# A change to a kernel

A Trainium2 kernel in raw Bass for eight cores. Each change is traced through the code before it is run; then its result is given, and at the end why.

## The inputs

From the reference program:

~~~python
D_MODEL = 1024
BATCH = 16
SEQ = 2048
DEPTH = 2
SSD_WIDTH = D_MODEL
SSD_HEAD_DIM = 64
SSD_HEADS = SSD_WIDTH // SSD_HEAD_DIM
SSD_GROUPS = 2
SSD_STATE = 128
SSD_CONV = 4
SSD_CHUNK = 128
SSD_CONV_DIM = SSD_WIDTH + 2 * SSD_GROUPS * SSD_STATE
ATTN_HEAD_DIM = 64
ATTN_WIDTH = D_MODEL // 2
ATTN_Q_HEADS = ATTN_WIDTH // ATTN_HEAD_DIM
ATTN_KV_HEADS = 2
WINDOW = 128
CONF_WIDTH = D_MODEL // 2
CONF_KERNEL = 31
MIX_WIDTH = SSD_WIDTH + ATTN_WIDTH + CONF_WIDTH
IN_SPLITS = (MIX_WIDTH, SSD_CONV_DIM, SSD_HEADS, ATTN_Q_HEADS * ATTN_HEAD_DIM,
             ATTN_KV_HEADS * ATTN_HEAD_DIM, ATTN_KV_HEADS * ATTN_HEAD_DIM, 2 * CONF_WIDTH)
D_IN_PROJ = sum(IN_SPLITS)
EPS = 1e-5
def setup_inputs(seed: int = 0) -> dict:
    key = jax.random.key(seed)
    ks = jax.random.split(key, 20)
    f32 = jnp.float32
    nrm = lambda k, s, sc: jax.random.normal(k, s, f32) * sc
    x = jax.random.normal(ks[0], (BATCH, SEQ, D_MODEL), f32)
    norm_w = 1.0 + nrm(ks[1], (DEPTH, D_MODEL), 0.02)
    w_in = nrm(ks[2], (DEPTH, D_MODEL, D_IN_PROJ), D_MODEL ** -0.5)
    ssd_conv_w = nrm(ks[3], (DEPTH, SSD_CONV, SSD_CONV_DIM), SSD_CONV ** -0.5)
    ssd_conv_b = nrm(ks[4], (DEPTH, SSD_CONV_DIM), 0.02)
    dt0 = jnp.exp(jax.random.uniform(ks[5], (DEPTH, SSD_HEADS), f32,
                                     math.log(1e-3), math.log(1e-1)))
    ssd_dt_bias = dt0 + jnp.log(-jnp.expm1(-dt0))
    ssd_a_log = jnp.log(jax.random.uniform(ks[6], (DEPTH, SSD_HEADS), f32, 1.0, 16.0))
    ssd_d = 1.0 + nrm(ks[7], (DEPTH, SSD_HEADS), 0.1)
    ssd_norm_w = 1.0 + nrm(ks[8], (DEPTH, SSD_WIDTH), 0.02)
    attn_sinks = nrm(ks[9], (DEPTH, ATTN_Q_HEADS), 1.0)
    conf_dw_w = nrm(ks[10], (DEPTH, CONF_KERNEL, CONF_WIDTH), CONF_KERNEL ** -0.5)
    conf_dw_b = nrm(ks[11], (DEPTH, CONF_WIDTH), 0.02)
    conf_ln_w = 1.0 + nrm(ks[12], (DEPTH, CONF_WIDTH), 0.02)
    conf_ln_b = nrm(ks[13], (DEPTH, CONF_WIDTH), 0.02)
    w_out = nrm(ks[14], (DEPTH, MIX_WIDTH, D_MODEL), MIX_WIDTH ** -0.5)
    final_norm_w = 1.0 + nrm(ks[15], (D_MODEL,), 0.02)
    return {"x": x, "norm_w": norm_w, "w_in": w_in, "ssd_conv_w": ssd_conv_w,
            "ssd_conv_b": ssd_conv_b, "ssd_dt_bias": ssd_dt_bias, "ssd_a_log": ssd_a_log,
            "ssd_d": ssd_d, "ssd_norm_w": ssd_norm_w, "attn_sinks": attn_sinks,
            "conf_dw_w": conf_dw_w, "conf_dw_b": conf_dw_b, "conf_ln_w": conf_ln_w,
            "conf_ln_b": conf_ln_b, "w_out": w_out, "final_norm_w": final_norm_w}
~~~

## The kernel

This version passes the check below. Parts that the changes do not touch are left out, as marked.

~~~python
from contextlib import ExitStack
import numpy as np
import concourse.bass as bass
import concourse.mybir as mybir
from concourse.bass_utils import run_bass_kernel_spmd
F32 = mybir.dt.float32
BF16 = mybir.dt.bfloat16
AF = mybir.ActivationFunctionType
ALU = mybir.AluOpType
D_MODEL = 1024
SEQ = 2048
BATCH = 16
NCORES = 8
T = 512
NCH = 4
NSLOT = 22
SLOT = 4096
EPS = 1e-5
# ... lines 19 to 21 left out
FILL_S = [
    [["o0"], ["o1"], ["q0"], ["o2"], ["o3"], ["q1"]],
    [["o4"], ["o5"], ["q2"], ["cg0"], ["ca0"], ["yt0", "q3", "cg1"]],
    [["o6"], ["o7"], ["ca1", "cg2"], ["ca2"], ["cg3"], ["yt1", "ca3"]],
    [["zc0"], ["zc1"], ["zc2"], ["zc3"], ["za0"], ["yt2", "za1", "za2", "za3"]],
]
PRE_A = ["ht0", "ht1", "ht2", "ht3"]
FILL_A = [
    ["z0", "v0", "v1", "x0", "x1", "x2", "cv0", "k0", "c0", "x3", "c1", "pt0", "x4", "pt1", "yt3", "c2"],
    ["x5", "pv0", "cv1", "c3", "x6", "cv2", "c4", "pt2", "x7", "c5", "pt3", "x8", "cv3", "c6"],
    ["x9", "pv1", "z1", "c7", "z2", "c8", "pt4", "c9", "pt5", "lr0", "z3", "z4"],
    ["x10", "pv2", "x11", "c10", "z5", "c11", "pt6", "ct0", "ct1", "z6", "pt7", "ct2", "ct3", "z7", "pv3"],
]
FIRST_A = [
    ["v0", "v1", "k0", "x0", "x1", "x2", "c0", "x3", "c1", "x4", "c2"],
    ["x5", "c3", "x6", "c4", "x7", "c5"],
# ... lines 38 to 44 stand in the diff
PER = dict(
    h=4, hT=4, kT=2, v1=2, dtr=2, dt=7, dte=2, xin=12, xh=12, xt=12, xbcT=12, gz=8, kzh=1, vh=1, qT=4, gza=4, gzc=4,
    sig=4, cin=4, Dh=1, cvt=4, bn=8, lnl=1, lnr=1, nmr=1, cn=4, csl=4, yTc=4, R=2, lrs=9, s1=4, xs=4, Btm=4, ea=4,
    xdt=4, cbm=4, lt=8, LT=8, xdd=8, M=8, yop=4, yo=4, ydp=4, yb=12, stp=4, S=4, Sd=4, Sbf=4, xsD=4, gs=8, gsl=4, gsr=4,
    ys=8, yT=4, sc=16, mm=8, ngm=16, pex=32, es=8, den=16, psc=32, ptc=8, oT=4, xres=8, ssq=4, ssl=2,
    rstd=2, fsq=4, fsl=2, frs=2, fx=4,
)
EVICT = {"o": "xres", "za": "gza", "zc": "gzc", "cg": "sig", "ca": "cin", "q": "qT", "cv": "cvt", "yt": "yT", "ht": "hT",
         "k": "kT", "v": "dtr", "x": "xin", "c": "xbcT", "ct": "csl", "z": "gz", "pt": "ptc", "pv": "oT",
         "lr": "lrs"}
# ... lines 55 to 63 stand in the diff
        return ["kv"]
    if k == "x":
        return ["X%d" % (i // 4)]
    if k == "c":
        return ["D%d" % (i // 6)]
    if k == "z":
        return ["Z%d" % (i // 4)]
    return [k] if k in ("q", "za", "zc", "cg", "ca") else []
def cols_of(b):
    return 3072 if b[0] == "D" else 2048 if b == "M4" else SLOT
def used(ap, b):
    return V(ap, [[512, 8], [1, 272]]) if b == "kv" else ap[:, 0:cols_of(b)]
# ... lines 76 to 84 stand in the diff
        self.layers = list(layers)
        nc = self.nc = bass.Bass("TRN2", target_bir_lowering=False)
        ntok = n_sc * T
        L = nlayers_total
        dt_ = nc.dram_tensor
        self.x_d = dt_("x", [ntok, D_MODEL], F32, kind="ExternalInput").ap()
        self.wpack = dt_("wpack", [L, NSLOT, 128, SLOT], F32, kind="ExternalInput").ap()
        self.pvec = dt_("pvec", [L, 128, 44], F32, kind="ExternalInput").ap()
        self.bvec = dt_("bvec", [L, 64], F32, kind="ExternalInput").ap()
        self.cbias = dt_("cbias", [L, 128, 512], F32, kind="ExternalInput").ap()
        self.fnw_d = dt_("fnw", [1, D_MODEL], F32, kind="ExternalInput").ap()
        self.taps_d = dt_("taps", [128, 656], F32, kind="ExternalInput").ap()
        self.cmat_d = dt_("cmat", [128, 1176], F32, kind="ExternalInput").ap()
        self.y_d = dt_("y", [ntok, D_MODEL], F32, kind="ExternalOutput").ap()
        self.wbf = dt_("wbf", [L, NSLOT, 128, SLOT], BF16).ap()
        self.xmid = [dt_("xmid%d" % l, [ntok, D_MODEL], F32).ap() for l in range(L)]
        self.steps = [(sc, l) for l in self.layers for sc in range(n_sc)]
        self.N = len(self.steps)
        self._plan()
        self._alloc()
    def _plan(self):
        self.gaps, self.units = {}, []
        for n in range(-1, self.N):
            if n >= 0:
                for j in range(NCH):
                    for p in range(6):
# ... lines 111 to 124 stand in the diff
                    self.where[(u.dn, b)] = len(self.loads)
                    self.loads.append((u.dn, b))
                    self.first_unit.append(u.idx)
                self.last_unit[self.where[(u.dn, b)]] = u.idx
        self.slot_of, self.follows, self.freed, held = [], [], {}, [None] * NR
        for g in range(len(self.loads)):
            s = min(range(NR), key=lambda i: -1 if held[i] is None else self.last_unit[held[i]])
            self.slot_of.append(s)
            self.follows.append(held[s])
            if held[s] is not None:
# ... lines 135 to 137 left out
        self.casts0 = ["wa", "wb", "wc", "wd"]
        self.landed, count = [], {}
        for g in range(len(self.loads)):
            name = ("rca%d" if g in self.first else "rld%d") % self.slot_of[g]
            count[name] = count.get(name, 0) + 16
# ... lines 143 to 145 left out
        self.xluse = [("n", 0, j) for j in range(2)]
        for n in range(self.N):
            if n + 1 < self.N:
# ... lines 149 to 167 stand in the diff
    def ends(self, n):
        return self.steps[n][0] % (SEQ // T) == SEQ // T - 1 or self.steps[n][0] == self.n_sc - 1
# ... lines 170 to 173 left out
    def _alloc(self):
# ... lines 175 to 182 left out
        self.fnw = sb("fnwb", [128, D_MODEL], F32)
# ... lines 184 to 188 left out
        self.xr_all = sb("xr", [128, 4, 512], F32)
        self.xr = [self.xr_all[:, i, :] for i in range(4)]
        self.ss = sb("ss", [128, 8], F32)
        self.fs = sb("fs", [128, 8], F32)
        self.junk = sb("junk", [128, 1024], BF16)
        self.h01 = sb("h01", [128, 2, 1024], BF16)
        self.hT = sb("hT", [128, 8, T], BF16)
# ... lines 196 to 216 left out
        self.Sst = sb("S", [128, 1024], F32)
# ... lines 218 to 239 left out
        self.aH, self.aL, self.aS, self.aR = [self.xs_tm[:, 256 * i:256 * i + 256] for i in range(4)]
        self.stage = self.ybuf
# ... lines 242 to 247 stand in the diff
        self.Mst = [V(self.gza, [[1, 2048]]), V(self.gzc, [[1, 2048]]), V(self.cin, [[1, 2048]]), V(xr, [[1, 2048]]),
                    V(xr, [[1, 2048]], 2048), V(self.Pm, [[1, 2048]]), V(self.h01, [[1, 2048]]), V(xl[0], [[1, 2048]]),
                    V(xl[1], [[1, 2048]])]
    def _sems(self, stack):
        names = list(PER) + ["fu", "cst", "ini", "bvi", "cbi", "bld"]
# ... lines 253 to 259 stand in the diff
    def wait_ge(self, e, name, value):
        key = (id(e), name)
        if value > self.seen.get(key, 0):
            e.wait_ge(self.sem[name], value)
            self.seen[key] = value
    def then_inc(self, inst, name, by=1):
        inst.then_inc(self.sem[name], by)
    def at(self, name, n, k):
        return n * PER[name] + k
    def unit_done(self, e, name, dn):
        self.wait_ge(e, "fu", self.of[(name, dn)].idx + 1)
    def evicted(self, e, u):
        if u.kind == "v":
            self.wait_ge(e, "v1", self.at("v1", u.dn, u.i + 1))
        per = 2 if u.kind in ("k", "lr") else 1
        self.wait_ge(e, EVICT[u.kind], self.at(EVICT[u.kind], u.dn, per * (u.i + 1)))
# ... lines 276 to 278 left out
    def xrow(self, e, dn, j):
        if dn == 0 and j >= 2:
            self.wait_ge(e, "x0%d" % j, 16)
# ... lines 282 to 285 left out
    def kept(self, e, l, b):
        if l == self.layers[0]:
            self.wait_ge(e, "wc%d_%d" % (l, WBLK[b]), 32 if b in ("M0", "M1", "M2", "M3") else 16)
# ... lines 289 to 291 left out
    def ring_free(self, e, g):
        f = self.follows[g]
        if f is not None:
# ... lines 295 to 301 left out
    def xsrc(self, n):
        l = self.layers.index(self.steps[n][1])
        return self.x_d if l == 0 else self.xmid[l - 1]
    def rows(self, t, n, j):
        sc = self.steps[n][0]
# ... lines 307 to 313 stand in the diff
                sp.dma_start(out=used(self.wbf[l0, WBLK[b]], b), in_=used(self.ring[self.slot_of[g]], b)).then_inc(
                    self.sem["wc%d_%d" % (l0, WBLK[b])], 16)
        for g in self.freed.get(u.idx, []):
            if g not in self.first:
# ... lines 318 to 322 left out
                sp.dma_start(out=used(self.ring[s], b), in_=used(self.wbf[l, WBLK[b]], b)).then_inc(self.sem["rld%d" % s], 16)
        if u.kind == "x" and dn == 0 and 1 <= u.i <= 9:
            self.sp_M(sp, u.i - 1)
        if u.name in ("x10", "x11") and dn == 0:
            i = u.i - 10
            self.wait_ge(sp, "bld", i + 1)
            sp.dma_start(out=self.wbf[l0, WBLK["D%d" % i]][:, 0:3072], in_=self.D0[i]).then_inc(
# ... lines 330 to 345 stand in the diff
            m = n - self.n_sc
            for half in halves:
                r = m * 8 + half * 4 + j
                self.wait_ge(sp, "xst%d" % (r % 4), 16 * (r // 4 + 1))
    def sp_xr(self, sp, n, k):
        if not 0 <= n < self.N:
            return
        half, j = divmod(k, 4)
        r = n * 8 + k
        if n == 0:
            self.kept(sp, self.layers[0], "M1")
            self.kept(sp, self.layers[0], "M2")
        self.sp_mid(sp, n, j, [half])
# ... lines 359 to 364 stand in the diff
        if i >= 2:
            k2, n2, j2 = self.xluse[i - 2]
            if k2 == "n":
                self.wait_ge(sp, "h", self.at("h", n2, j2 + 1))
            else:
                self.wait_ge(sp, "fy%d" % (i % 2), 16 * self.fy_count(i - 2))
        if kind == "n":
            if n == 1:
                self.kept(sp, self.layers[0], "M3")
                self.kept(sp, self.layers[0], "M4")
            self.sp_mid(sp, n, j, [0, 1])
            src = self.xsrc(n)
        else:
            for half in range(2):
                r = n * 8 + half * 4 + j
                self.wait_ge(sp, "xst%d" % (r % 4), 16 * (r // 4 + 1))
            src = self.xmid[-1]
        sp.dma_start(out=self.xl[i % 2], in_=self.rows(src, n, j)).then_inc(self.sem["xl%d" % (i % 2)], 16)
    def fy_count(self, i):
        return sum(1 for k in range(i % 2, i + 1, 2) if self.xluse[k][0] == "f")
    def sp_rel(self, sp, n):
        self.wait_ge(sp, "cin", self.at("cin", n, 4))
        self.wait_ge(sp, "Dh", self.at("Dh", n, 0))
        for gg in range(4):
            for p in range(4):
                sp.dma_start(out=V(self.Dt[p * 32:(p + 1) * 32, gg, 8:9], [[4 * 136, 4], [1, 128]]),
                             in_=V(self.cin[gg * 32:(gg + 1) * 32, 0, p * 128:p * 128 + 1], [[T, 4], [1, 128]])).then_inc(
                                 self.sem["rel"], 16)
    def sp_M(self, sp, k):
        l0, b = self.layers[0], 13 + k // 2
        self.wait_ge(sp, "bld", 3 + k)
        sp.dma_start(out=self.wbf[l0, b][:, (k % 2) * 2048:(k % 2 + 1) * 2048], in_=self.Mst[k]).then_inc(
            self.sem["wc%d_%d" % (l0, b)], 16)
    def sp_program(self, sp):
        for j in range(2):
            self.sp_xl(sp, ("n", 0, j))
        sp.dma_start(out=self.stage, in_=self.cmat_d[:, 0:1024]).then_inc(self.sem["dcm"], 16)
        for j in range(2, 4):
            sp.dma_start(out=self.x0[j - 2], in_=self.rows(self.x_d, 0, j)).then_inc(self.sem["x0%d" % j], 16)
        for l in self.layers:
            sp.dma_start(out=self.pv[l], in_=self.pvec[l]).then_inc(self.sem["dpv%d" % l], 16)
        sp.dma_start(out=self.taps, in_=self.taps_d).then_inc(self.sem["dtap"], 16)
        for l in self.layers:
            sp.dma_start(out=self.bv[l], in_=self.bvec[l:l + 1, :].partition_broadcast(128)).then_inc(self.sem["dbv%d" % l], 16)
        sp.dma_start(out=self.stage2[:, 0:144], in_=self.cmat_d[:, 1024:1168]).then_inc(self.sem["dnm"], 16)
        sp.dma_start(out=self.scl, in_=self.cmat_d[:, 1168:1176]).then_inc(self.sem["dscl"], 16)
# ... lines 411 to 417 stand in the diff
                    for u in self.gaps.get((n, "S", j, p), []):
                        self.sp_unit(sp, u)
            for a in range(-1, NCH):
                for u in self.gaps.get((n, "A", a, 0), []):
# ... lines 422 to 428 stand in the diff
        if self.step > 0 and self.later:
            l, b, q = self.later.pop(0)
            rows = slice(32 * q, 32 * q + 32)
            pool.dma_start(out=self.wbf[l, WBLK[b]][rows], in_=self.wpack[l, WBLK[b]][rows]).then_inc(
                self.sem[self.group[(l, b)][0]], 16)
    def pool_first(self, pool, now):
        l0 = self.layers[0]
        while self.due and self.due[0][0] <= now:
# ... lines 437 to 439 left out
            pool.dma_start(out=used(self.ring[self.slot_of[g]], b), in_=used(self.wpack[l0, WBLK[b]], b)).then_inc(
                self.sem["rca%d" % self.slot_of[g]], 16)
# ... lines 442 to 448 left out
    def pool_store(self, pool, n, k):
        if not 0 <= n < self.N:
            return
        half, j = divmod(k, 4)
        r = n * 8 + k
        l = self.layers.index(self.steps[n][1])
        self.wait_ge(pool, "xres", self.at("xres", n, k + 1))
        pool.dma_start(out=self.rows(self.xmid[l], n, j)[:, half * 512:(half + 1) * 512], in_=self.xr[r % 4]).then_inc(
            self.sem["xst%d" % (r % 4)], 16)
    def pool_y(self, pool, m, j):
        i = self.xlidx[("f", m, j)]
        self.wait_ge(pool, "fx", self.at("fx", self.fin_no(m), j + 1))
        pool.dma_start(out=self.rows(self.y_d, m, j), in_=self.xl[i % 2]).then_inc(self.sem["fy%d" % (i % 2)], 16)
# ... lines 462 to 477 left out
    def pool_S(self, pool, n, j):
# ... lines 479 to 485 left out
        self.then_inc(pool.tensor_tensor(out=S3, in0=S3, in1=cdb, op=ALU.mult), "Sd")
# ... lines 487 to 496 left out
    def pool_A(self, pool, n):
        dn = n + 1
# ... lines 499 to 512 left out
        for a in range(NCH):
            for u in self.gaps[(n, "A", a, 0)]:
                if u.kind == "x":
# ... lines 516 to 518 left out
                if n < 0:
                    self.due += [(u.idx + 8, g) for g in self.freed.get(u.idx, []) if g in self.first]
                    self.pool_first(pool, u.idx)
            if n >= 0 and a == 1:
                self.unit_done(pool, "cv3", n)
                if self.ends(n):
                    self.then_inc(pool.memset(self.Dt[:, :, 0:8], 0.0), "Dh")
# ... lines 526 to 532 stand in the diff
            for p in range(2):
                self.pool_R(pool, dn, p)
        if n < 0:
            self.pool_first(pool, len(self.units))
    def pool_program(self, pool):
# ... lines 538 to 541 left out
        self.due = [(0, g) for g in sorted(self.first) if self.follows[g] is None]
        self.pool_first(pool, 0)
        self.wait_ge(pool, "ini", 8)
        for n in range(-1, self.N):
            self.step = n
            if n >= 0:
                for l in {self.steps[n][1]}:
                    self.wait_ge(pool, "dbv%d" % l, 16)
                for j in range(NCH):
                    self.pool_S(pool, n, j)
                    if n == 0:
                        b = self.casts0[j]
                        pool.dma_start(out=self.wbf[l0, WBLK[b]], in_=self.wpack[l0, WBLK[b]]).then_inc(
                            self.sem["wc%d_%d" % (l0, WBLK[b])], 16)
                    self.pool_cast(pool)
            if n + 1 < self.N and self.steps[n + 1][1] != l0:
                while self.later:
                    self.pool_cast(pool)
# ... lines 560 to 569 stand in the diff
            k, i, dn, bank = u.kind, u.i, u.dn, u.bank
# ... lines 571 to 577 stand in the diff
                self.wait_ge(pe, "oT", self.at("oT", dn, j + 1))
                for q in range(2):
                    w3 = V(self.wslot(pe, dn, "wabcd"[0] + "abcd"[2 * half + q]), [[512, 8], [1, 512]])
# ... lines 581 to 583 left out
            elif k in ("q", "zc", "cg", "ca", "za", "x", "k"):
                b = {"x": "X%d" % (i // 4), "k": "kv"}.get(k, k)
                s3 = V(self.wslot(pe, dn, b), [[512, 8], [1, 512]])
                self.wait_ge(pe, "hT", self.at("hT", dn, 4))
                c0 = (i % 4) * 128
                for kc in range(8):
                    m = pe.matmul(ps[:, bank, :], lhsT=s3[:, kc, c0:c0 + 128], rhs=hT[:, kc, :], start=(kc == 0), stop=(kc == 7))
            elif k == "z":
                s3 = V(self.wslot(pe, dn, "Z%d" % (i // 4)), [[512, 8], [1, 512]])
                j = i % 4
                self.wait_ge(pe, "hT", self.at("hT", dn, j + 1))
# ... lines 595 to 597 left out
            elif k == "v":
                s3 = V(self.wslot(pe, dn, "kv"), [[512, 8], [1, 512]])
                self.wait_ge(pe, "hT", self.at("hT", dn, 2 * i + 2))
# ... lines 601 to 617 left out
            elif k == "cv":
                l = self.steps[dn][1]
                self.wait_ge(pe, "cbi", 5 * (self.layers.index(l) + 1))
                self.wait_ge(pe, "rel", 256 * (dn + 1))
# ... lines 622 to 658 left out
            elif k == "yt":
# ... lines 660 to 662 left out
            elif k == "ht":
# ... lines 664 to 667 left out
    def pe_program(self, pe):
        ps, psb, xbcT = self.ps, self.psb, self.xbcT
        self.wait_ge(pe, "cst", 3)
        for n in range(-1, self.N):
            if n >= 0:
                for j in range(NCH):
                    self.pe_S(pe, n, j)
# ... lines 675 to 681 stand in the diff
        self.wait_ge(pe, "xbcT", self.at("xbcT", n, 12))
        self.wait_ge(pe, "dt", self.at("dt", n, 7))
# ... lines 684 to 698 left out
        for hh in range(2):
            if hh:
                self.wait_ge(pe, "LT", self.at("LT", n, 2 * j + 1))
            elif j:
                self.wait_ge(pe, "S", self.at("S", n, j))
# ... lines 704 to 737 left out
    def pe_A(self, pe, n, a):
        ps = self.ps
        if n >= 0:
# ... lines 741 to 747 left out
            for b in range(4):
                if b == 2:
                    self.wait_ge(pe, "S", self.at("S", n, 4))
# ... lines 751 to 754 left out
        self.pe_units(pe, self.gaps[(n, "A", a, 0)])
    def act_units(self, act, us):
# ... lines 757 to 762 stand in the diff
            self.wait_ge(act, "fu", u.idx + 1)
            if k == "q":
                self.wait_ge(act, "sc", self.at("sc", dn, 0))
                o = act.copy(self.qT[:, i, :], pb)
            elif k == "za":
                self.wait_ge(act, "oT", self.at("oT", dn, 0))
                self.kept(act, self.layers[0], "M0")
                o = act.activation(out=self.gza[:, i, :], in_=pb, func=AF.Silu)
            elif k == "zc":
                self.wait_ge(act, "yTc", self.at("yTc", dn, 0))
                self.kept(act, self.layers[0], "M0")
                o = act.activation(out=self.gzc[:, i, :], in_=pb, func=AF.Silu)
            elif k == "cg":
                self.wait_ge(act, "cin", self.at("cin", dn, i))
                self.wait_ge(act, "cbi", 5 * len(self.layers))
                o = act.activation(out=self.sig, in_=pb, func=AF.Tanh, scale=0.5)
# ... lines 779 to 783 left out
            elif k == "ct":
                self.wait_ge(act, "yTc", self.at("yTc", dn, max(i - 1, 0)))
                o = act.activation(out=self.csl[:, i % 2, :], in_=self.psb[:, u.bank, 0:T], func=AF.Silu,
                                   scale=pv[:, 36 + i:37 + i], bias=pv[:, 40 + i:41 + i])
            elif k == "k":
# ... lines 789 to 791 left out
                self.then_inc(act.copy(kz[0:64, 0, 128:640], pb[0:64, :]), "kT")
# ... lines 793 to 801 left out
    def act_norm(self, act, dn, pr):
        ss = self.ss
        for j in (2 * pr, 2 * pr + 1):
# ... lines 805 to 808 left out
            self.then_inc(act.activation(out=self.junk, in_=x, func=AF.Square, accum_out=ss[:, j:j + 1]), "ssq")
        sl = slice(4 + 2 * pr, 6 + 2 * pr)
        self.wait_ge(act, "ssq", self.at("ssq", dn, 2 * pr + 2))
        self.then_inc(act.activation(out=ss[:, sl], in_=ss[:, 2 * pr:2 * pr + 2], func=AF.Ln, scale=1.0 / D_MODEL, bias=EPS), "ssl")
        self.wait_ge(act, "ssl", self.at("ssl", dn, pr + 1))
        self.then_inc(act.activation(out=ss[:, sl], in_=ss[:, sl], func=AF.Exp, scale=-0.5), "rstd")
    def act_fin(self, act, m, pr):
        fs, k = self.fs, self.fin_no(m)
        for j in (2 * pr, 2 * pr + 1):
            i = self.xlidx[("f", m, j)]
            self.wait_ge(act, "xl%d" % (i % 2), 16 * (i // 2 + 1))
            self.wait_ge(act, "fx", self.at("fx", k - 1, j + 1))
            self.wait_junk(act)
            self.njunk("fsq", self.at("fsq", k, j + 1))
            self.then_inc(act.activation(out=self.junk, in_=self.xl[i % 2], func=AF.Square, accum_out=fs[:, j:j + 1]), "fsq")
        sl = slice(4 + 2 * pr, 6 + 2 * pr)
        self.wait_ge(act, "fsq", self.at("fsq", k, 2 * pr + 2))
# ... lines 826 to 831 stand in the diff
    def njunk(self, name, value):
        self.junk_last = (name, value)
    def act_gs(self, act, n, j):
# ... lines 835 to 837 left out
        for g in range(2):
            self.then_inc(act.activation(out=self.junk[:, g * 512:(g + 1) * 512], in_=self.ybuf[:, g * 512:(g + 1) * 512],
                                         func=AF.Square, accum_out=self.gss[:, g:g + 1]), "gs")
        self.njunk("gs", self.at("gs", n, 2 * j + 2))
        self.wait_ge(act, "gs", self.at("gs", n, 2 * j + 2))
        self.then_inc(act.activation(out=self.gss[:, 2:4], in_=self.gss[:, 0:2], func=AF.Ln, scale=1.0 / 512, bias=EPS), "gsl")
        self.wait_ge(act, "gsl", self.at("gsl", n, j + 1))
        self.then_inc(act.activation(out=self.gss[:, 2:4], in_=self.gss[:, 2:4], func=AF.Exp, scale=-0.5), "gsr")
    def act_Sbf(self, act, n, j):
        self.wait_ge(act, "S", self.at("S", n, j + 1))
        self.wait_ge(act, "yop", self.at("yop", n, j + 1))
        self.then_inc(act.copy(self.Sbf, self.Sst), "Sbf")
    def act_S(self, act, n, j):
# ... lines 851 to 862 left out
        self.then_inc(act.activation(out=self.ea, in_=ps[:, 6, 384:416], func=AF.Exp), "ea")
# ... lines 864 to 875 left out
        for p in range(2 if j < 2 else 0, 6):
            if (j, p) in ((1, 5), (2, 5)) and n + 1 < self.N:
                self.act_norm(act, n + 1, j - 1)
            self.act_units(act, self.gaps[(n, "S", j, p)])
    def act_A(self, act, n, a):
        ps, sm = self.ps, self.sm
        dn = n + 1
        if a == 1 and dn < self.N:
            dts = self.dts
            self.wait_ge(act, "dt", self.at("dt", dn, 3))
            self.then_inc(act.activation(out=dts[:, 3, :], in_=dts[:, 2, :], func=AF.Exp), "dte")
            self.wait_ge(act, "dte", self.at("dte", dn, 1))
            self.then_inc(act.activation(out=dts[:, 3, :], in_=dts[:, 3, :], func=AF.Ln, bias=1.0), "dte")
# ... lines 889 to 895 stand in the diff
                self.wait_ge(act, "cn", self.at("cn", n, 0))
                self.then_inc(act.activation(out=self.rs4[:, 4:8], in_=self.rs4[:, 0:4], func=AF.Exp, scale=-0.5), "lnr")
            for hf in range(2):
                self.wait_ge(act, "ngm", self.at("ngm", n, 4 * a + 2 * hf + 1))
                if a:
                    self.unit_done(act, "pt%d" % (2 * a - 2 + hf), n)
                if n + 1 < self.N:
                    self.unit_done(act, "ht3", n + 1)
                self.kept(act, self.layers[0], "M2")
                for hd in range(4 * hf, 4 * hf + 4):
                    b, g = divmod(hd, 2)
                    self.then_inc(act.activation(out=self.Pm[:, hd, :], in_=ps[:, self.SCB[b], g * 256:(g + 1) * 256], func=AF.Exp,
                                                 scale=0.125, bias=sm[:, 1, hd:hd + 1], accum_out=sm[:, 2, hd:hd + 1]), "pex")
                self.wait_ge(act, "ngm", self.at("ngm", n, 4 * a + 2 * hf + 2))
# ... lines 910 to 917 stand in the diff
            self.act_norm(act, 0, pr)
        for l in self.layers:
            bv = self.bv[l]
            self.wait_ge(act, "dbv%d" % l, 16)
            self.then_inc(act.activation(out=bv[:, 16:32], in_=bv[:, 16:32], func=AF.Exp), "bvi")
        for l in self.layers:
            self.wait_ge(act, "dpv%d" % l, 16)
        for n in range(-1, self.N):
            if n >= 0:
                for j in range(NCH):
                    self.act_S(act, n, j)
                self.act_gs(act, n, 3)
                self.act_Sbf(act, n, 3)
# ... lines 931 to 938 stand in the diff
        ps, psb = self.ps, self.psb
        for u in us:
            k, i, dn = u.kind, u.i, u.dn
            if k not in ("o", "ca", "yt", "ht", "v", "x", "pt", "pv", "lr"):
                if k == "ct":
                    self.dve_yTc(dve, dn, i)
                continue
# ... lines 946 to 952 stand in the diff
            elif k == "ca":
                self.wait_ge(dve, "sig", self.at("sig", dn, i + 1))
                if dn:
                    self.unit_done(dve, "ct3", dn - 1)
                self.kept(dve, self.layers[0], "M1")
                self.then_inc(dve.scalar_tensor_tensor(out=V(self.cin[:, i, 0:1], [[128, 4], [1, 128]]),
                                                       in0=V(self.sig, [[1, 4], [4, 128]]), scalar=1.0,
                                                       in1=V(pb, [[1, 4], [4, 128]]), op0=ALU.add, op1=ALU.mult), "cin")
            elif k == "yt":
                if dn:
                    self.unit_done(dve, "o%d" % (4 + i), dn - 1)
                self.kept(dve, self.layers[0], "D0")
                self.kept(dve, self.layers[0], "D1")
                self.tt(dve, self.yT[:, 0:8, i * 128:(i + 1) * 128], V(psb[:, u.bank, 0:1], [[128, 8], [1, 128]]),
                        V(pv[:, 8:9], [[1, 8], [0, 128]]), ALU.mult, "yT")
# ... lines 968 to 974 left out
            elif k == "x":
# ... lines 976 to 982 left out
                self.then_inc(dve.tensor_copy(self.xbc_in[i % 3][:, 3:515], pb), "xin")
# ... lines 984 to 1018 left out
    def dve_h(self, dve, dn, pr):
        for j in (2 * pr, 2 * pr + 1):
            self.wait_ge(dve, "rstd", self.at("rstd", dn, pr + 1))
            x = self.xrow(dve, dn, j)
            if dn:
                self.unit_done(dve, "ht%d" % j, dn - 1)
                if dn > 1:
                    self.unit_done(dve, "pt7", dn - 2)
                self.kept(dve, self.layers[0], "M2")
                self.kept(dve, self.layers[0], "M3")
            self.then_inc(dve.tensor_scalar_mul(self.h[j], x, self.ss[:, 4 + j:5 + j]), "h")
    def dve_fin(self, dve, m, pr):
        k = self.fin_no(m)
        self.wait_ge(dve, "dfn", 16)
        for j in (2 * pr, 2 * pr + 1):
            i = self.xlidx[("f", m, j)]
            self.wait_ge(dve, "frs", self.at("frs", k, pr + 1))
# ... lines 1036 to 1041 stand in the diff
            self.unit_done(dve, "yt%d" % (j - 1), n)
        elif n:
            self.unit_done(dve, "yt3", n - 1)
# ... lines 1045 to 1047 left out
    def dve_S(self, dve, n, j):
# ... lines 1049 to 1053 left out
        self.tt(dve, V(self.cbTm, [[128, 2], [1, 128]]), V(ps[:, 6, 0:1], [[128, 2], [1, 128]]),
                V(self.U_b, [[0, 2], [1, 128]]), ALU.mult, "cbm")
# ... lines 1056 to 1091 left out
        if j == 3 and self.ends(n):
            self.then_inc(dve.memset(Sst, 0.0), "S")
# ... lines 1094 to 1104 left out
    def dve_dt(self, dve, dn, part):
# ... lines 1106 to 1121 left out
        self.then_inc(dve.scalar_tensor_tensor(out=dtt, in0=dtx, scalar=0.0, in1=de, op0=ALU.max, op1=ALU.add), "dt")
# ... lines 1123 to 1133 left out
    def dve_lr(self, dve, dn, pb):
# ... lines 1135 to 1142 left out
        self.then_inc(dve.tensor_copy(aH, pb[:, 0:256]), "lrs")
# ... lines 1144 to 1148 left out
        self.then_inc(dve.scalar_tensor_tensor(out=aS, in0=aH, scalar=scl[:, 0:1], in1=aL, op0=ALU.mult, op1=ALU.add), "lrs")
        self.wait_ge(dve, "lrs", l0 + 4)
        self.then_inc(dve.tensor_scalar(out=aR, in0=aS, scalar1=scl[:, 2:3], scalar2=scl[:, 3:4], op0=ALU.mult, op1=ALU.add), "lrs")
# ... lines 1152 to 1167 left out
    def dve_A(self, dve, n, a):
        ps, sm = self.ps, self.sm
        dn = n + 1
# ... lines 1171 to 1173 left out
        if n >= 0:
            bv = self.bv[self.steps[n][1]]
            for hf in range(2):
# ... lines 1177 to 1183 left out
                self.then_inc(dve.scalar_tensor_tensor(out=sm[:, 1, sl], in0=sm[:, 0, sl], scalar=-0.125,
                                                       in1=bv[:, 56 + 4 * hf:60 + 4 * hf], op0=ALU.mult, op1=ALU.min), "ngm")
                self.wait_ge(dve, "ngm", self.at("ngm", n, 4 * a + 2 * hf + 1))
                self.wait_ge(dve, "es", self.at("es", n, 2 * a))
                self.tt(dve, sm[:, 3, sl], sm[:, 1, sl], bv[:, 48 + 4 * hf:52 + 4 * hf], ALU.add, "ngm")
            if a == 0:
                self.dve_ys(dve, n, 3)
        us = self.gaps[(n, "A", a, 0)]
        scale = {}
        if n >= 0:
            names = [u.name for u in us]
            for hf in range(2):
                scale.setdefault(max(names.index("pt%d" % (2 * a + hf)) - 2, 0), []).append(hf)
# ... lines 1197 to 1209 stand in the diff
                for q in range(4):
                    self.wait_ge(dve, "bn", self.at("bn", n, q + 1))
                    self.wait_ge(dve, "lnl", self.at("lnl", n, 0))
                    self.then_inc(dve.bn_aggr(self.mv[:, q, :], self.bst[:, q, :]), "bn")
    def dve_cn(self, dve, n):
        self.wait_ge(dve, "lnr", self.at("lnr", n, 1))
        self.wait_ge(dve, "rel", 256 * (n + 1))
        for q in range(4):
            self.then_inc(dve.tensor_scalar(out=self.cn[:, q, :], in0=self.cvt[:, q, :], scalar1=self.mv[:, q, 0:1],
                                            scalar2=self.rs4[:, 4 + q:5 + q], op0=ALU.subtract, op1=ALU.mult), "cn")
        if self.fin_of(n) is not None:
            self.dve_fin(dve, self.fin_of(n), 0)
# ... lines 1222 to 1245 left out
    def dve_bias(self, dve):
        for i, l in enumerate(self.layers):
# ... lines 1248 to 1260 left out
            self.then_inc(dve.scalar_tensor_tensor(out=cb, in0=cb, scalar=self.stage[:, 0:1], in1=lo, op0=ALU.mult, op1=ALU.add),
                          "cbi")
        self.wait_ge(dve, "cbi", 5 * len(self.layers))
    def dve_program(self, dve):
# ... lines 1265 to 1271 left out
        for pr in range(2):
            self.dve_h(dve, 0, pr)
        self.wait_ge(dve, "dpv%d" % self.layers[0], 16)
        for n in range(-1, self.N):
            if n >= 0:
                for j in range(NCH):
                    self.dve_S(dve, n, j)
            self.dve_units(dve, self.gaps[(n, "A", -1, 0)])
            if n < 0:
# ... lines 1281 to 1290 stand in the diff
        self._sems(self.stack)
        self.sp_program(nc.sync)
# ... lines 1293 to 1297 left out
def _consts():
    cm = np.zeros((128, 1176), np.float32)
    idx = np.arange(128)
    cm[:, 0:128] = np.eye(128, dtype=np.float32)
    cm[:, 128:256] = (idx[:, None] <= idx[None, :])
    cm[:, 256:384] = (idx[:, None] > idx[None, :])
    cm[:, 384:512] = 1.0
    cm[:, 512:640] = np.where(idx[None, :] > idx[:, None], 0.0, NEG)
# ... lines 1306 to 1316 left out
def pack_weights(w_in, w_out, ssd_conv_w, conf_dw_w):
# ... lines 1318 to 1331 left out
    rows = list(range(1024)) + [1024 + i for i in pair] + list(range(1536, 2048))
# ... lines 1333 to 1356 left out
        for half in range(2):
# ... lines 1358 to 1403 left out
def kernel(x, norm_w, w_in, ssd_conv_w, ssd_conv_b, ssd_dt_bias, ssd_a_log, ssd_d,
# ... lines 1405 to 1417 left out
    fnw = final_norm_w.reshape(1, D_MODEL)
# ... lines 1419 to 1428 left out
~~~

## The check

Each version is built for the chip and then run in the instruction-level simulator with its race detector on. The run must end, and the outputs must be finite and agree with the reference within bounds. A version can fail by a data race, a semaphore race, a deadlock, NaN or inf, wrong values, a read of memory that it has not written, or a refusal by the build. The simulator fills memory that was never written with NaN and refuses most reads of bytes that still belong to an earlier tile.

## Change 1, to the kernel above

~~~diff
--- before.py
+++ after.py
@@ -38,7 +38,12 @@
     ["x8", "c6", "x9", "c7", "lr0", "z0", "c8", "z1", "c9", "z2"],
     ["x10", "x11", "c10", "z3", "c11", "z4", "z5", "z6", "z7"],
 ]
-LAST = ["o%d" % k for k in range(8)]
+LAST_A = [
+    ["cv0", "cv1", "cv2", "cv3", "yt3", "pt0", "pt1"],
+    ["pv0", "ct0", "ct1", "pt2", "ct2", "ct3", "pt3"],
+    ["o0", "pv1", "o1", "pt4", "o2", "pt5"],
+    ["pv2", "o3", "o4", "pt6", "o5", "pt7", "pv3", "o6", "o7"],
+]
 NEXT = ("ht", "k", "v", "x", "c", "z", "lr")
 WBLK = {"X0": 0, "X1": 1, "X2": 2, "q": 3, "ca": 4, "cg": 5, "zc": 6, "Z0": 7, "Z1": 8, "za": 9, "kv": 10, "D0": 11,
         "D1": 12, "M0": 13, "M1": 14, "M2": 15, "M3": 16, "M4": 17, "wa": 18, "wb": 19, "wc": 20, "wd": 21}
@@ -55,9 +60,10 @@
 def split(u):
     k = u.rstrip("0123456789")
     return k, int(u[len(k):])
-def blocks_of(k, i):
+def blocks_of(u):
+    k, i = u.kind, u.i
     if k == "o":
-        return ["wa", "wb"] if i < 4 else ["wc", "wd"]
+        return ["wc", "wd"] if u.half else ["wa", "wb"]
     if k == "cv":
         return ["M%d" % s for s in range(36 * i // 32, (36 * i + 35) // 32 + 1)]
     if k in ("k", "v"):
@@ -76,9 +82,10 @@
 def V(ap, dims, off=0):
     return bass.AP(ap.tensor, int(ap.offset) + off, [list(ap.ap[0])] + [list(d) for d in dims])
 class Unit:
-    def __init__(self, idx, name, dn):
+    def __init__(self, idx, name, dn, last):
         self.idx, self.name, self.dn = idx, name, dn
         self.kind, self.i = split(name)
+        self.half, self.j = (self.i % 2, self.i // 2) if last else divmod(self.i, 4)
 class Builder:
     def __init__(self, n_sc, layers, final_norm, nlayers_total=2):
         self.n_sc = n_sc
@@ -111,14 +118,13 @@
                         self._gap(n, "S", j, p, FILL_S[j][p])
             self._gap(n, "A", -1, 0, PRE_A)
             for a in range(NCH):
-                self._gap(n, "A", a, 0, FILL_A[a] if n >= 0 else FIRST_A[a])
-        self._gap(self.N, "S", 0, 0, LAST)
+                self._gap(n, "A", a, 0, FIRST_A[a] if n < 0 else LAST_A[a] if n == self.N - 1 else FILL_A[a])
         self.of = {(u.name, u.dn): u for u in self.units}
         self.loads, self.where, self.first_unit, self.last_unit = [], {}, [], {}
         for u in self.units:
             u.bank = u.idx % NF
             u.before = self.units[u.idx - NF] if u.idx >= NF else None
-            for b in blocks_of(u.kind, u.i):
+            for b in blocks_of(u):
                 if u.dn == 0 and b in ("D0", "D1"):
                     continue
                 if (u.dn, b) not in self.where:
@@ -149,19 +155,20 @@
                 self.xluse += [("n", n + 1, j) for j in range(NCH)]
             if self.fin_of(n) is not None:
                 self.xluse += [("f", self.fin_of(n), j) for j in range(NCH)]
-        self.xluse += [("f", self.N - 1, j) for j in range(NCH)]
         self.xlidx = {x: i for i, x in enumerate(self.xluse)}
     def fin_of(self, n):
         return n - 1 if n >= 1 and self.steps[n - 1][1] == self.layers[-1] else None
+    def last(self, n):
+        return int(n == self.N - 1)
     def fin_no(self, m):
         return m - self.n_sc * (len(self.layers) - 1)
     def _gap(self, n, ph, j, p, names):
         us = []
         for name in names:
             k, i = split(name)
-            dn = n - 1 if k == "o" else n + 1 if k in NEXT else n
+            dn = n - 1 if k == "o" and ph == "S" else n + 1 if k in NEXT else n
             if 0 <= dn < self.N:
-                u = Unit(len(self.units), name, dn)
+                u = Unit(len(self.units), name, dn, dn == self.N - 1)
                 self.units.append(u)
                 us.append(u)
         self.gaps[(n, ph, j, p)] = us
@@ -242,6 +249,7 @@
         self.cbst = V(self.PT.bitcast(F32), [[1, 1024]])
         self.stage2 = self.sig
         self.x0 = [V(self.xr_all, [[1, 1024]], 1024 * i) for i in range(2)]
+        self.xf = self.x0 + [V(self.hT.bitcast(F32), [[1, 1024]], 1024 * i) for i in range(2)]
         self.D0 = [V(self.yT, [[1, 3072]], 3072 * i) for i in range(2)]
         self.taps = V(self.yT.bitcast(F32), [[1, 656]], 3072)
         xr, xl = self.xr_all.bitcast(BF16), [x.bitcast(BF16) for x in self.xl]
@@ -253,7 +261,7 @@
         self.sem = {k: stack.enter_context(self.nc.semaphore("s_" + k)) for k in names}
         dmas = ["dcm", "dnm", "dscl", "dfn", "dtap", "x02", "x03"] + ["d%s%d" % (k, l) for l in self.layers for k in ("pv", "bv", "cb")]
         dmas += ["rld%d" % i for i in range(NR)] + ["rca%d" % i for i in range(NR)] + ["xl0", "xl1", "fy0", "fy1"] + ["xr%d" % i for i in range(4)]
-        dmas += ["rel"] + ["xst%d" % i for i in range(4)] + ["wc%d_%d" % (l, k) for l in self.layers[:1] for k in range(NSLOT)]
+        dmas += ["rel", "yl"] + ["xst%d" % i for i in range(4)] + ["wc%d_%d" % (l, k) for l in self.layers[:1] for k in range(NSLOT)]
         dmas += sorted({name for name, members in self.group.values()})
         self.sem.update({k: stack.enter_context(self.nc.semaphore("d_" + k)) for k in dmas})
         self.seen = {}
@@ -307,7 +315,7 @@
         return t[sc * T + j * 128: sc * T + (j + 1) * 128, :]
     def sp_unit(self, sp, u):
         n, dn, l0 = self.step, u.dn, self.layers[0]
-        for b in blocks_of(u.kind, u.i):
+        for b in blocks_of(u):
             g = self.where.get((dn, b))
             if g in self.first and self.first_unit[g] == u.idx:
                 self.wait_ge(sp, *self.landed[g])
@@ -330,16 +338,21 @@
                 self.sem["wc%d_%d" % (l0, WBLK["D%d" % i])], 16)
         if u.name == "zc1":
             self.sp_rel(sp, dn)
-        for k in {"o2": [4], "o3": [5], "o4": [6, 7]}.get(u.name, []):
-            self.sp_xr(sp, dn, k)
-        if u.name == "pv1":
-            for k in range(4):
+        if dn < self.N - 1:
+            for k in {"o2": [4], "o3": [5], "o4": [6, 7]}.get(u.name, []):
                 self.sp_xr(sp, dn, k)
+            if u.name == "pv1":
+                for k in range(4):
+                    self.sp_xr(sp, dn, k)
+        elif u.name == "cv0":
+            for j in range(NCH):
+                self.sp_xf(sp, j)
         if u.name in ("q2", "cg2") and n + 1 < self.N:
             for j in (0, 1) if u.name == "q2" else (2, 3):
                 self.sp_xl(sp, ("n", n + 1, j))
-        if u.name in ("cv1", "pv2") and self.fin_of(dn) is not None:
-            for j in (0, 1) if u.name == "cv1" else (2, 3):
+        fins = ("zc2", "pv1") if self.last(n) else ("cv1", "pv2")
+        if u.name in fins and self.fin_of(dn) is not None:
+            for j in (0, 1) if u.name == fins[0] else (2, 3):
                 self.sp_xl(sp, ("f", self.fin_of(dn), j))
     def sp_mid(self, sp, n, j, halves):
         if self.xsrc(n) is not self.x_d:
@@ -359,6 +372,15 @@
         self.wait_ge(sp, "xst%d" % (r % 4), 16 * (r // 4))
         sp.dma_start(out=self.xr[r % 4], in_=self.rows(self.xsrc(n), n, j)[:, half * 512:(half + 1) * 512]).then_inc(
             self.sem["xr%d" % (r % 4)], 16)
+    def sp_xf(self, sp, j):
+        n = self.N - 1
+        if j < 2:
+            for i in range(4):
+                self.wait_ge(sp, "xst%d" % i, 32 * n)
+        else:
+            self.unit_done(sp, "za3", n)
+        self.sp_mid(sp, n, j, [0, 1])
+        sp.dma_start(out=self.xf[j], in_=self.rows(self.xsrc(n), n, j)).then_inc(self.sem["xr%d" % j], 16)
     def sp_xl(self, sp, use):
         kind, n, j = use
         i = self.xlidx[use]
@@ -411,7 +433,7 @@
         for i, l in enumerate(self.layers):
             sp.dma_start(out=self.cbst[:, i * 512:(i + 1) * 512], in_=self.cbias[l]).then_inc(self.sem["dcb%d" % l], 16)
         sp.dma_start(out=self.fnw, in_=self.fnw_d.partition_broadcast(128)).then_inc(self.sem["dfn"], 16)
-        for n in range(-1, self.N + 1):
+        for n in range(-1, self.N):
             self.step = n
             for j in range(NCH):
                 for p in range(6):
@@ -422,7 +444,9 @@
                     self.sp_unit(sp, u)
         n = self.N - 1
         for j in range(NCH):
-            self.sp_xl(sp, ("f", n, j))
+            self.wait_ge(sp, "fx", self.at("fx", self.fin_no(n), j + 1))
+            sp.dma_start(out=self.rows(self.y_d, n, j), in_=self.xf[j]).then_inc(self.sem["yl"], 16)
+        self.wait_ge(sp, "yl", 64)
         for i in range(2):
             self.wait_ge(sp, "fy%d" % i, 16 * sum(1 for k in range(i, len(self.xluse), 2) if self.xluse[k][0] == "f"))
     def pool_cast(self, pool):
@@ -526,7 +550,7 @@
                 else:
                     self.then_inc(pool.tensor_copy(self.Dt[:, :, 0:8], self.Dt[:, :, 128:136]), "Dh")
             m = self.fin_of(n) if n >= 0 else None
-            if m is not None and a == 2:
+            if m is not None and a == 2 - self.last(n):
                 for j in (0, 1):
                     self.pool_y(pool, m, j)
         if dn < self.N:
@@ -560,10 +584,6 @@
             self.pool_A(pool, n)
         for j in (2, 3):
             self.pool_y(pool, self.N - 2, j)
-        for k in range(8):
-            self.pool_store(pool, self.N - 1, k)
-        for j in range(NCH):
-            self.pool_y(pool, self.N - 1, j)
     def pe_units(self, pe, us):
         ps, psb, hT, yT = self.ps, self.psb, self.hT, self.yT
         for u in us:
@@ -571,7 +591,7 @@
             if u.before is not None:
                 self.evicted(pe, u.before)
             if k == "o":
-                half, j = divmod(i, 4)
+                half, j = u.half, u.j
                 cs = slice(j * 128, (j + 1) * 128)
                 self.wait_ge(pe, "yTc", self.at("yTc", dn, 4))
                 self.wait_ge(pe, "yT", self.at("yT", dn, 4))
@@ -675,7 +695,6 @@
             self.pe_units(pe, self.gaps[(n, "A", -1, 0)])
             for a in range(NCH):
                 self.pe_A(pe, n, a)
-        self.pe_units(pe, self.gaps[(self.N, "S", 0, 0)])
     def pe_S(self, pe, n, j):
         ps, psb, xbcT = self.ps, self.psb, self.xbcT
         cs = slice(j * 128, (j + 1) * 128)
@@ -757,6 +776,8 @@
         for u in us:
             k, i, dn = u.kind, u.i, u.dn
             if k in ("o", "ca", "yt", "ht", "v", "x", "pt", "pv", "lr"):
+                if k == "o" and self.last(dn) and u.half:
+                    self.act_last(act, u.j)
                 continue
             pb = self.ps[:, u.bank, :]
             pv = self.pv[self.steps[dn][1]]
@@ -826,6 +847,18 @@
         self.then_inc(act.activation(out=fs[:, sl], in_=fs[:, 2 * pr:2 * pr + 2], func=AF.Ln, scale=1.0 / D_MODEL, bias=EPS), "fsl")
         self.wait_ge(act, "fsl", self.at("fsl", k, pr + 1))
         self.then_inc(act.activation(out=fs[:, sl], in_=fs[:, sl], func=AF.Exp, scale=-0.5), "frs")
+    def act_last(self, act, j):
+        n, fs = self.N - 1, self.fs
+        k = self.fin_no(n)
+        self.wait_ge(act, "xres", self.at("xres", n, 2 * j + 2))
+        self.wait_ge(act, "fx", self.at("fx", k - 1, 4))
+        self.wait_junk(act)
+        self.njunk("fsq", self.at("fsq", k, j + 1))
+        self.then_inc(act.activation(out=self.junk, in_=self.xf[j], func=AF.Square, accum_out=fs[:, j:j + 1]), "fsq")
+        self.wait_ge(act, "fsq", self.at("fsq", k, j + 1))
+        self.then_inc(act.activation(out=fs[:, 4 + j:5 + j], in_=fs[:, j:j + 1], func=AF.Ln, scale=1.0 / D_MODEL, bias=EPS), "fsl")
+        self.wait_ge(act, "fsl", self.at("fsl", k, j + 1))
+        self.then_inc(act.activation(out=fs[:, 4 + j:5 + j], in_=fs[:, 4 + j:5 + j], func=AF.Exp, scale=-0.5), "frs")
     def wait_junk(self, act):
         if self.junk_last is not None:
             self.wait_ge(act, *self.junk_last)
@@ -889,7 +922,7 @@
         early = 1 if a == 0 and dn < self.N else 0
         self.act_units(act, self.gaps[(n, "A", a, 0)][:early])
         if n >= 0:
-            if a == 2:
+            if a == 2 - self.last(n):
                 self.wait_ge(act, "bn", self.at("bn", n, 8))
                 self.then_inc(act.activation(out=self.rs4[:, 0:4], in_=V(self.mv[:, 0, 1:2], [[2, 4]]), func=AF.Ln, bias=EPS), "lnl")
                 self.wait_ge(act, "lnl", self.at("lnl", n, 1))
@@ -910,8 +943,8 @@
                 self.then_inc(act.activation(out=sm[:, 4, 4 * hf:4 * hf + 4], in_=sm[:, 3, 4 * hf:4 * hf + 4], func=AF.Exp), "es")
         self.act_units(act, self.gaps[(n, "A", a, 0)][early:])
         m = self.fin_of(n) if n >= 0 else None
-        if m is not None and a in (1, 3):
-            self.act_fin(act, m, a // 2)
+        if m is not None and a + self.last(n) in (1, 3):
+            self.act_fin(act, m, (a + self.last(n)) // 2)
     def act_program(self, act):
         self.junk_last = None
         for pr in range(2):
@@ -931,8 +964,6 @@
             self.act_units(act, self.gaps[(n, "A", -1, 0)])
             for a in range(NCH):
                 self.act_A(act, n, a)
-        for pr in range(2):
-            self.act_fin(act, self.N - 1, pr)
     def tt(self, dve, out, a, b, op, name):
         self.then_inc(dve.tensor_tensor(out=out, in0=a, in1=b, op=op), name)
     def dve_units(self, dve, us):
@@ -946,7 +977,13 @@
             pb = ps[:, u.bank, :]
             pv = self.pv[self.steps[dn][1]]
             self.wait_ge(dve, "fu", u.idx + 1)
-            if k == "o":
+            if k == "o" and self.last(dn):
+                x = self.xf[u.j][:, u.half * 512:(u.half + 1) * 512]
+                self.wait_ge(dve, "xr%d" % u.j, 16 * (2 * dn + 1))
+                self.tt(dve, x, pb, x, ALU.add, "xres")
+                if not u.half and u.j:
+                    self.dve_last(dve, u.j - 1)
+            elif k == "o":
                 r = dn * 8 + i
                 self.wait_ge(dve, "xr%d" % (r % 4), 16 * (r // 4 + 1))
                 self.tt(dve, self.xr[r % 4], pb, self.xr[r % 4], ALU.add, "xres")
@@ -1036,6 +1073,11 @@
             self.wait_ge(dve, "xl%d" % (i % 2), 16 * (i // 2 + 1))
             self.then_inc(dve.scalar_tensor_tensor(out=self.xl[i % 2], in0=self.xl[i % 2], scalar=self.fs[:, 4 + j:5 + j],
                                                    in1=self.fnw, op0=ALU.mult, op1=ALU.mult), "fx")
+    def dve_last(self, dve, j):
+        k = self.fin_no(self.N - 1)
+        self.wait_ge(dve, "frs", self.at("frs", k, j + 1))
+        self.then_inc(dve.scalar_tensor_tensor(out=self.xf[j], in0=self.xf[j], scalar=self.fs[:, 4 + j:5 + j], in1=self.fnw,
+                                               op0=ALU.mult, op1=ALU.mult), "fx")
     def dve_ys(self, dve, n, j):
         self.wait_ge(dve, "gsr", self.at("gsr", n, j + 1))
         if j:
@@ -1197,13 +1239,15 @@
         for i, u in enumerate(us):
             for hf in scale.get(i, []):
                 self.dve_P(dve, n, a, hf)
-            if u.name == "pt4" and n >= 0:
+            if u.name == ("ct0" if self.last(n) else "pt4") and n >= 0:
                 self.dve_cn(dve, n)
+            if u.name == "pt6" and self.last(n):
+                self.dve_fin(dve, n - 1, 1)
             self.dve_units(dve, [u])
         if a == 1 and dn < self.N:
             self.dve_dt(dve, dn, 1)
         if n >= 0:
-            if a == 1:
+            if a == 1 - self.last(n):
                 for q in range(4):
                     self.wait_ge(dve, "cvt", self.at("cvt", n, 4))
                     self.then_inc(dve.bn_stats(self.bst[:, q, :], self.cvt[:, q, :]), "bn")
@@ -1281,10 +1325,7 @@
                 self.dve_start(dve)
             for a in range(NCH):
                 self.dve_A(dve, n, a)
-        self.dve_fin(dve, self.N - 2, 1)
-        self.dve_units(dve, self.gaps[(self.N, "S", 0, 0)])
-        for pr in range(2):
-            self.dve_fin(dve, self.N - 1, pr)
+        self.dve_last(dve, 3)
     def build(self):
         nc = self.nc
         self.stack = ExitStack()
~~~

### Trace

1. The hunks, in the diff's order.
   - `LAST` becomes `LAST_A`: the last step's o units move into its own A phase.
   - `blocks_of(u)` and `Unit.half/j`: in the last step half = i%2 and j = i//2.
   - `_plan`, `_gap`: o in phase A gets dn = n, and the step-N gap is dropped.
   - `xluse` loses ("f", N-1, j); `last(n)` is new.
   - `xf`: two views of `xr_all`, two of `hT`; new semaphore `yl`.
   - `sp_unit`, `sp_xf`: last-step residual rows go to `xf` through `xr0..3`; the loads of fin N-2 move to zc2 and pv1.
   - `sp_program` stores y from `xf`.
   - Pool: `pool_y` at a = 1 in the last step; tail stores dropped.
   - PE: o takes half and j from the unit; tail call dropped.
   - ACT: `act_last` on odd o units; lnl/lnr at a = 1; `act_fin` at a = 0 and 2; tail dropped.
   - DVE: o adds into `xf`; `dve_last`; `dve_cn` at ct0; `dve_fin(n-1, 1)` at pt6; bn at a = 0.

2. Numbers. Sixteen rows of 2048 tokens over 8 cores make 4096 tokens, and T = 512 gives n_sc = 8 if a core takes two whole sequences. With both layers in one builder N = 16 and the last step is n = 15. `fin_no(m) = m - 8`, so fin 14 has index 6 and the last step has index 7. The differences below do not depend on n_sc, as long as it is at least 2.

3. Weights of the o units. o0 has half 0, j 0 and takes wa, wb; o1 has half 1, j 0 and takes wc, wd; o7 has half 1, j 3. `blocks_of` and the PE name `"abcd"[2 * half + q]` agree. In ordinary steps `divmod(i, 4)` reproduces the old rule, i < 4 for wa and wb. This closes.

4. Are the `xf` views safe to fill? `xf[0]` covers xr slots 0 and 1, `xf[1]` slots 2 and 3: 1024 fp32 each out of 4 × 512. For j < 2 the line `self.wait_ge(sp, "xst%d" % i, 32 * n)` asks 480 at n = 15, which is two stores per slot for steps 0 to 14. `hT` holds 8 × 512 bf16 = 2048 fp32, two rows of 1024. Its last readers are the q, ca, cg, zc and za units of the last step, and za3 ends FILL_S; no ht, x or z unit with dn = 16 exists. `self.unit_done(sp, "za3", n)` waits for it, and the Trainium skill (TensorE page) says MATMULs start and complete in program order. The fills are ordered.

5. Semaphore `xr`. Fifteen steps put 2 × 16 on each slot, 480. `sp_xf` adds 16 to `xr%d` % j, and DVE waits `16 * (2 * dn + 1)` = 496. It matches, and the later half of the same j needs no new wait.

6. Counts of `xres`. DVE increments it once per o unit in the order o0..o7. `act_last(j)` waits `at("xres", 15, 2*j + 2)`: o1 gives 2 for j = 0, o7 gives 8 for j = 3. The count is right.

7. `fsl` and `frs` have PER 2, yet `act_last` increments each four times. Index 7 is the last index, so values 15 to 18 follow 14 and nothing comes after. No collision.

8. Does `act_last` have waits that its place in the ACT queue can meet? The line is `self.wait_ge(act, "fx", self.at("fx", k - 1, 4))`. With k = 7 and PER fx = 4 this asks fx ≥ 28: all four increments of fin 14, indices 25 to 28. The prior pattern, `act_fin`, asks only `at("fx", k - 1, j + 1)`.

9. Who supplies 25 to 28? `dve_fin(14, 0)` runs inside `dve_cn`, at ct0 in A[1], and gives 25 and 26. It needs frs ≥ 13 from `act_fin(14, 0)`, issued at the end of a = 0, since a + 1 = 1. That half is placed early enough. `dve_fin(14, 1)` runs at `if u.name == "pt6" and self.last(n)`, in A[3], gives 27 and 28, and first waits `at("frs", 6, 2)` = 14.

10. Who supplies frs 14? `act_fin(14, 1)`, from `if m is not None and a + self.last(n) in (1, 3)`: a = 2 gives 3 and 3 // 2 = 1. In `act_A` that line stands after `self.act_units(act, self.gaps[(n, "A", a, 0)][early:])`.

11. What do the ACT units of a = 2 contain? `LAST_A[2]` is o0, pv1, o1, pt4, o2, pt5. `_gap` gives these o units dn = 15, and o1 has half 1, so `if k == "o" and self.last(dn) and u.half` calls `act_last(act, 0)`. `early` is 0 there. The ACT queue for a = 2 is therefore: softmax work, then `act_last(0)` with its wait for fx 28, then `act_fin(14, 1)`.

12. Could `wait_ge` elide that wait? It skips only values not above `seen`. The latest earlier ACT waits on fx are those of `act_fin(14, 0)` at `at("fx", 5, j + 1)`, at most 22 by then. 28 is larger, so the instruction is emitted.

13. Could another instruction raise fx to 28? The other writer printed is `dve_last`, and `dve_last(0)`, called at o2, waits `at("frs", 7, 1)` = 15, which comes after frs 14 from the same blocked ACT queue. DVE stops there in A[2], before pt6. The removed tail held `self.dve_fin(dve, self.N - 2, 1)` after the loop, so the loop did not already cover this pair; the call at pt6 replaces it. Some DVE lines are left out, but any `dve_fin(14, 1)` would still need frs 14 from ACT.

14. The cycle closes. ACT at `act_last(0)` waits for fx 28 with fx at 26; DVE waits for frs 15 with frs at 13; frs 14 sits behind ACT's own wait. The Trainium skill (PSUM page) calls the ScalarE queue strict FIFO, so `act_fin(14, 1)` cannot pass it.

15. Remaining places, briefly. The bn work at the end of a = 0 precedes lnl at a = 1, and lnr precedes `dve_cn` at ct0; cv0..3 are in A[0]. `pool_y(14, 0/1)` at a = 1 follows fx 25 and 26, so SP's loads at pv1 can be issued. zc2's load waits on the fy of fin 13, whose store stands in lines left out. Nothing here breaks earlier on the printed lines.

16. Weighing: buffers and counts hold, but the wait in `act_last` depends on work queued behind it on its own engine. It is met on every schedule, in A[2] of the last step, before any final output of step 15 is stored. The forecast is a deadlock.

Verdict before the run: it deadlocks (chance of passing: 3 in 100).

### Result

The version deadlocked.

~~~text
DeadlockException: Deadlock detected!
simulate(): machine quiescent with 5 timeline(s) still parked — deadlock:
  Core 0: DVE waits for ACT, ACT waits for DVE.
  Core 0: DVE is stuck at I-35878 (EventSemaphore, just before kernel.py:1079): s_frs (Sem169) is 13 and must be >= 15. ACT I-28511 (Activation, kernel.py:861) would add 1, but comes 5 instructions after I-28506, where ACT is stuck; 4 more instructions would add to it.
  Core 0: ACT is stuck at I-28506 (EventSemaphore, just before kernel.py:857): s_fx (Sem170) is 26 and must be >= 28. DVE I-35879 (TensorScalarPtr, kernel.py:1079) would add 1, but comes 1 instruction after I-35878, where DVE is stuck; 5 more instructions would add to it.
  Core 0: PE is stuck at I-23504 (EventSemaphore, just before kernel.py:667): s_ptc (Sem161) is 125 and must be >= 126. DVE I-35881 (TensorCopy, kernel.py:1031) would add 1, but comes 3 instructions after I-35878, where DVE is stuck; 2 more instructions would add to it.
  Core 0: PL is stuck at I-3442 (EventSemaphore, just before kernel.py:485): s_fx (Sem170) is 26 and must be >= 27. DVE I-35879 (TensorScalarPtr, kernel.py:1079) would add 1, but comes 1 instruction after I-35878, where DVE is stuck; 5 more instructions would add to it.
  Core 0: SP is stuck at I-1468 (EventSemaphore, just before kernel.py:448): s_fx (Sem170) is 26 and must be >= 29. DVE I-35879 (TensorScalarPtr, kernel.py:1079) would add 1, but comes 1 instruction after I-35878, where DVE is stuck; 5 more instructions would add to it.
~~~

## Trying a fix

Steps 8 to 14 found it: ACT at `act_last(0)` has s_fx 26 and needs 28, while DVE in `dve_last(0)` has s_frs 13 and needs 15. Both halves of fin 14 must precede the last step's counts, so `act_fin(14, 1)` and `dve_fin(14, 1)` must move ahead.

~~~diff
--- before.py
+++ after.py
@@ -942,8 +942,10 @@
                 self.wait_ge(act, "ngm", self.at("ngm", n, 4 * a + 2 * hf + 2))
                 self.then_inc(act.activation(out=sm[:, 4, 4 * hf:4 * hf + 4], in_=sm[:, 3, 4 * hf:4 * hf + 4], func=AF.Exp), "es")
+        m = self.fin_of(n) if n >= 0 else None
+        if m is not None and self.last(n) and a == 2:
+            self.act_fin(act, m, 1)
         self.act_units(act, self.gaps[(n, "A", a, 0)][early:])
-        m = self.fin_of(n) if n >= 0 else None
-        if m is not None and a + self.last(n) in (1, 3):
-            self.act_fin(act, m, (a + self.last(n)) // 2)
+        if m is not None and a in ((0,) if self.last(n) else (1, 3)):
+            self.act_fin(act, m, a // 2)
     def act_program(self, act):
         self.junk_last = None
@@ -1242,5 +1244,5 @@
             if u.name == ("ct0" if self.last(n) else "pt4") and n >= 0:
                 self.dve_cn(dve, n)
-            if u.name == "pt6" and self.last(n):
+            if u.name == "o2" and self.last(n):
                 self.dve_fin(dve, n - 1, 1)
             self.dve_units(dve, [u])
~~~

ACT now reaches frs 14 before `act_last(0)`, and DVE reaches fx 28 at o2 before `dve_last(0)`. The loads at pv1 follow `pool_y` in A[1], and SP does not wait for pv1 itself, so they can land. All counts keep their order. The later fx waits of `act_last` are then already met. The residual risk is a race or wrong values in the final rows, which the deadlock hid; the printed waits cover both `xf` halves. Chance of passing: 86 in 100.

The patched version passed the check.

The run confirms that the two moves together give a version that ends with correct outputs; it was not run on a chip. The patch cures the fault: both halves of fin 14 now precede the last step's counts on ACT and DVE. It gives up the pt6 placement: DVE now waits for fin 14's second half at o2, ahead of pt5. Neither hunk was tested alone.

## Why change 1 failed

The rule comes from the code: fsq, fsl, frs and fx carry absolute totals shared by all the final norms, so each engine must issue the norms in index order, and no wait may need an increment behind it in its own queue. Before the change the o units of the last step and its norm stood after the loop, behind both halves of fin N-2 on ACT and on DVE. The Trainium skill calls the ScalarE queue strict FIFO. A chip would hang too, since the waits cannot be satisfied.

The trace in hindsight. The forecast was right, by the true cause: step 11 decided it, with 13 and 14. Step 7 is false: "values 15 to 18 follow 14 and nothing comes after. No collision." `act_last(0)` is queued before `act_fin(14, 1)`, so its Exp, if reached, would raise frs from 13 to 14. Step 10 shares the slip in giving frs 14 to `act_fin(14, 1)`; in that queue order the call would give the next one. Step 9 makes the same slip for fx in saying that `dve_fin(14, 1)` gives 27 and 28: `dve_last(0)` at o2 and `dve_last(1)` at o4 are queued ahead of it on DVE, so they would give 27 and 28, and the call at pt6 would give 29 and 30. Step 16 repeats the error in saying that the counts hold: those of fsq, fsl, frs and fx do not. The collision is a second block: after its own Square, fsq would be 27, while `act_last(0)` waits `at("fsq", 7, 1)` = 29, so relaxing the fx wait alone would not do (not run). The patched version removes both blocks by restoring the order of the norms. Step 15 left the zc2 load's fy wait to unprinted lines; SP parked at the final store settles that it passed.

To carry over. When work is moved earlier into a phase that still runs another user of the same semaphores, list each engine's queue in order and check that every absolute count waited for is produced ahead of it, not behind it on the waiting engine.
